# A change to a kernel

A Trainium2 kernel in raw Bass. Each change is traced through the code before it is run; then its result is given, and at the end why.

## The inputs

From the reference program:

~~~python
D_MODEL = 1024
BATCH = 1
SEQ = 512
DEPTH = 1
MIX_WIDTH = D_MODEL
DIFF_WIDTH = MIX_WIDTH // 2
RET_WIDTH = MIX_WIDTH - DIFF_WIDTH
N_DIFF_HEADS = 4
DIFF_V_DIM = DIFF_WIDTH // N_DIFF_HEADS
DIFF_QK_DIM = DIFF_V_DIM // 2
N_RET_HEADS = 4
RET_V_DIM = RET_WIDTH // N_RET_HEADS
RET_QK_DIM = RET_V_DIM // 2
DIFF_QK_COLS = N_DIFF_HEADS * 2 * DIFF_QK_DIM
RET_QK_COLS = N_RET_HEADS * RET_QK_DIM
SPLIT_SIZES = (DIFF_QK_COLS, DIFF_QK_COLS, DIFF_WIDTH, RET_QK_COLS, RET_QK_COLS, RET_WIDTH, RET_WIDTH)
SPLIT_POINTS = (512, 1024, 1536, 1792, 2048, 2560)
IN_COLS = 3072
ROPE_THETA = 500000.0
ROPE_FRACTION = 4
RET_THETA = 10000.0
Q_BLOCK = 128
RET_CHUNK = 128
N_KEYS = 128
N_EXPERTS = N_KEYS * N_KEYS
PEER_HEADS = 8
PEER_TOPK = 16
PEER_KEY_DIM = 256
PEER_TOKEN_BLOCK = 128
EPS = 1e-6
RWKV_HEAD = 64
D_RWKV = D_MODEL // 2
N_RWKV_HEADS = D_RWKV // RWKV_HEAD
DECAY_LORA = 64
AAA_LORA = 64
GATE_LORA = 160
LN_X_EPS = 64e-5
D_CONV = D_MODEL // 2
CONV_WIDTH = 3
def setup_inputs(seed=0):
    out = dict(first_inputs(seed))
    for name, value in second_inputs(seed + 1).items():
        if name != "x":
            out[name + "_2"] = value
    return out
def setup_inputs(seed=0):
    import zlib
    import numpy as np
    out = dict(_drawn_inputs(seed))
    spreads = {}
    factors = {'diff_lambda': 3.791,
     'ret_norm_g': 2.721,
     'b_gate_2': 8.0,
     'w_lora_w_2': 8.0,
     'a0_2': 5.353,
     'k_k_2': 3.568,
     'k_a_2': 3.192,
     'ln_x_w_2': 4.117,
     'ln_x_b_2': 8.0,
     'norm_xattn_2': 8.0,
     'norm_mem_2': 7.927,
     'norm_mlp_2': 6.406}
    for name, (base, spread) in spreads.items():
        noise = np.random.default_rng([zlib.crc32(name.encode()), seed]).standard_normal(out[name].shape)
        drawn = base * np.exp(spread * noise) if base else spread * noise
        out[name] = __import__('jax').numpy.asarray(drawn.astype(out[name].dtype))
    for name, factor in factors.items():
        out[name] = (out[name] * factor).astype(out[name].dtype)
    return out
~~~

## The kernel

This version passes the check below. Parts that the changes do not touch are left out, as marked.

~~~python
import math
import concourse.bass as bass
from concourse import mybir
# ... lines 4 to 9 stand in the diff
AX = mybir.AxisListType
P = 128
T = 512
TT = T // P
D = 1024
C = D // P
# ... lines 16 to 25 left out
PEER_HEADS = 8
TOPK = 16
LOWEST = -3.0e38
LISTS = 2 * PEER_HEADS
PICKS = PEER_HEADS * TOPK
# ... lines 31 to 42 left out
UP_DENSE = 2 * C
# ... lines 44 to 46 left out
H = T // 2
# ... lines 48 to 61 left out
        self.sem = ctx.enter_context(nc.semaphore(name))
# ... lines 63 to 65 left out
class Weights:
    AHEAD = 2
    def __init__(self, ctx, nc, sources, orders):
        self.nc = nc
        self.orders = orders
        self.raw = ctx.enter_context(nc.sbuf_tensor("weights_raw", [P, RING, UNIT], F32))
        self.hi = [ctx.enter_context(nc.sbuf_tensor(f"weights_hi{k}", [P, C, P], F32R)) for k in range(RING)]
        self.lo = [ctx.enter_context(nc.sbuf_tensor(f"weights_lo{k}", [P, C, P], F32R)) for k in range(RING)]
        self.loaded = [Signal(ctx, nc, f"weights_loaded{k}") for k in range(RING)]
        self.hi_ready = Signal(ctx, nc, "weights_hi_ready")
        self.lo_ready = Signal(ctx, nc, "weights_lo_ready")
# ... lines 77 to 79 left out
        self.u0 = 0
# ... lines 81 to 94 left out
    def load(self, sp, k, slot, dram, index, free=True):
        if free:
            sp.wait_ge(self.lo_ready.sem, k + (self.u0 + 1 - RING))
# ... lines 98 to 102 left out
    def load_stage(self, sp, n):
        first, last = self.u0 + RING, min(self.u0 + RING + n, self.total)
        v = first
        while v < last:
            dram, index = self.source(v)
            run = min(last - v, self.in_sequence(v))
            if run >= 2 * RING:
                with sp.Fori(0, run // RING) as i:
# ... lines 111 to 117 left out
    def hi_step(self, act, loop, k, per):
# ... lines 119 to 122 left out
        self.nc.scalar.activation(self.hi[slot][:, :, :], self.raw[:, slot, :].rearrange("p (c n) -> p c n", c=C),
                                  ACT.Copy).then_inc(self.hi_ready.sem, 1)
    def lo_step(self, eng, loop, k, per):
        slot = (self.u0 + k) % RING
        eng.wait_ge(self.hi_ready.sem, self.u0 + k + 1 if loop is None else loop * per + (self.u0 + k + 1))
        eng.tensor_tensor(self.lo[slot][:, :, :], self.raw[:, slot, :].rearrange("p (c n) -> p c n", c=C),
                                     self.hi[slot][:, :, :].bitcast(F32), ALU.subtract).then_inc(self.lo_ready.sem, 1)
    def lo_part(self, eng, loop, k, per, part, parts):
        slot = (self.u0 + k) % RING
        chunks = slice(part * C // parts, (part + 1) * C // parts)
        if part == 0:
            eng.wait_ge(self.hi_ready.sem, loop * per + (self.u0 + k + 1))
        ins = eng.tensor_tensor(self.lo[slot][:, chunks, :], self.raw[:, slot, :].rearrange("p (c n) -> p c n", c=C)[:, chunks, :],
                                self.hi[slot][:, chunks, :].bitcast(F32), ALU.subtract)
        if part == parts - 1:
            ins.then_inc(self.lo_ready.sem, 1)
    def multiply_chunk(self, pe, loop, k, per, out, acts, c):
        slot = (self.u0 + k) % RING
        if c == 0:
            pe.wait_ge(self.lo_ready.sem, loop * per + (self.u0 + k + 1))
        for n, (w, a) in enumerate(((self.hi, acts[0]), (self.hi, acts[1]), (self.lo, acts[0]))):
            mm = self.nc.tensor.matmul(out, w[slot][:, c, :], a[:, c, :], start=c == 0 and n == 0, stop=c == C - 1 and n == 2)
        return mm
    def multiply(self, pe, loop, k, per, out, acts, first=True, last=True, chunks=range(C), tokens=T, before_chunk=None):
        slot = (self.u0 + k) % RING
        pe.wait_ge(self.lo_ready.sem, self.u0 + k + 1 if loop is None else loop * per + (self.u0 + k + 1))
        hi, lo = acts
        n = 0
        for j, c in enumerate(chunks):
            if before_chunk:
                before_chunk(c)
            for w, a in ((self.hi, hi), (self.hi, lo), (self.lo, hi)):
                n += 1
                mm = self.nc.tensor.matmul(out, w[slot][:, c, :], a[:, j, 0:tokens],
                                           start=first and n == 1, stop=last and n == 3 * len(chunks))
        return mm
def build_program(nc, aps, out_t, stop=99):
# ... lines 160 to 171 left out
    with ctx:
# ... lines 173 to 176 left out
        def sb(name, shape, dt=F32, c=None, side="left"):
            name = fresh(name)
            return (c or ctx).enter_context(nc.sbuf_tensor(name, shape, dt, side=side))
        def sig(name):
            return Signal(ctx, nc, name)
        weights = Weights(ctx, nc, units, {names.index("u_conv"): CONV_ORDER, names.index("u_merge"): MERGE_ORDER})
# ... lines 183 to 187 left out
        psum = ctx.enter_context(nc.psum_tensor("psum", [P, 8, T], F32))
# ... lines 189 to 214 left out
        class Norm:
# ... lines 216 to 234 left out
            def lo_step(self, dve, c):
                self.there(dve, c)
                dve.wait_ge(pre_hi.sem, pre_hi.at(self.parts_before + c + 1))
                nc.vector.scalar_tensor_tensor(self.lo[:, c, :], self.src[:, c, 0:self.width], gains[:, self.gain, c:c + 1],
                                               self.hi[:, c, :].bitcast(F32), ALU.mult, ALU.subtract).then_inc(pre_lo.sem, 1)
# ... lines 240 to 270 left out
        class Parts:
# ... lines 272 to 275 left out
            def scalar_hi(self, act):
                for c, src, gain, other in self.parts:
                    if other is not None:
                        act.wait_ge(part_product.sem, part_product.at([part[0] for part in self.times].index(c) + 1))
                    nc.scalar.activation(self.hi[:, c, :], src, ACT.Copy, scale=gain).then_inc(pre_hi.sem, 1)
                for hi, lo, src in self.more:
                    nc.scalar.activation(hi, src, ACT.Copy).then_inc(pre_hi.sem, 1)
            def scalar_rstd(self, act):
                pass
            def vector(self, dve):
                for c, src, gain, other in self.times:
                    nc.vector.tensor_tensor(src, src, other, ALU.mult).then_inc(part_product.sem, 1)
                for n, (c, src, gain, other) in enumerate(self.parts):
                    dve.wait_ge(pre_hi.sem, pre_hi.at(n + 1))
                    nc.vector.scalar_tensor_tensor(self.lo[:, c, :], src, gain, self.hi[:, c, :].bitcast(F32),
                                                   ALU.mult, ALU.subtract).then_inc(pre_lo.sem, 1)
                for n, (hi, lo, src) in enumerate(self.more):
                    dve.wait_ge(pre_hi.sem, pre_hi.at(len(self.parts) + n + 1))
                    nc.vector.tensor_tensor(lo, src, hi.bitcast(F32), ALU.subtract).then_inc(pre_lo.sem, 1)
# ... lines 295 to 307 left out
        def linear(n, acts, evacuate, engine, tokens=T, prologue=False, norm=None, parts=None, more=(), before=None, then=None, along=None):
# ... lines 309 to 316 left out
            with ExitStack() as local, nc.Block() as block:
# ... lines 318 to 329 left out
                def evac(eng, loop, k):
                    eng.wait_ge(w.unit_done.sem, w.done(k) if loop is None else loop * RING + w.done(k))
                    evacuate(loop, k, psum[:, bank(k), 0:tokens]).then_inc(out_free.sem, 1)
# ... lines 333 to 392 left out
                def _(pe):
                    def chunk_there(c):
                        pre.chunk_there(pe, c)
                    def product(loop, k, before_chunk=None):
                        pe.wait_ge(out_free.sem, base + k + 1 if loop is None else loop * RING + (base + k + 1))
                        w.multiply(pe, loop, k, RING, psum[:, bank(k), 0:tokens], acts,
                                   tokens=tokens, before_chunk=before_chunk).then_inc(w.unit_done.sem, 1)
# ... lines 400 to 423 left out
        def scaled(dst, tokens=T):
            return lambda loop, k, bank: nc.vector.tensor_tensor(dst(at(loop, k)), bank, rstd[:, 0:tokens], ALU.mult)
# ... lines 426 to 470 left out
        def head_norm(src, average, eps, center, floor=None, products=None, finish=None, split_to=None):
            with ExitStack() as local, nc.Block() as block:
# ... lines 473 to 485 left out
                def _(act):
# ... lines 487 to 502 left out
                    if split_to:
                        for j in range(4):
                            act.wait_ge(gn_out.sem, gn_out.at(j + 1))
                            nc.scalar.activation(split_to[1][:, j, :], src[:, j, :], ACT.Copy, scale=split_to[0]).then_inc(split_hi_ready.sem, 1)
                @block.vector
                def _(dve):
                    if center:
                        for j in range(4):
                            dve.wait_ge(gn_mean.sem, gn_mean.at(j + 1))
                            nc.vector.tensor_tensor(src[:, j, :], src[:, j, :], psum[:, j, :], ALU.subtract).then_inc(gn_centred.sem, 1)
# ... lines 513 to 521 left out
                    if split_to:
                        for j in range(4):
                            dve.wait_ge(split_hi_ready.sem, split_hi_ready.at(j + 1))
                            nc.vector.scalar_tensor_tensor(split_to[2][:, j, :], src[:, j, :], split_to[0], split_to[1][:, j, :].bitcast(F32),
                                                           ALU.mult, ALU.subtract)
# ... lines 527 to 549 left out
        rest_read, gated = sig("later_projection_read"), sig("ret_gate_ready")
        average_set = sig("average_set")
        scale = DIFF_QK ** -0.5
# ... lines 553 to 568 left out
        with ExitStack() as local, nc.Block() as block:
# ... lines 570 to 584 left out
            local.close()
            mix_stack.close()
            acts_stack = ExitStack()
            ctx.enter_context(acts_stack)
            next_hi = sb("act_hi", [P, C, T], F32R, acts_stack)
# ... lines 590 to 596 stand in the diff
            queries = sb("queries", [P, LISTS, T], F32, peer_local)
            keys = sb("keys", [P, LISTS, P], F32, peer_local)
            keys_loaded = sig("keys_loaded")
            QUERY = REST + C
            free0 = out_free.base + RING
# ... lines 602 to 604 left out
            def _(sp):
# ... lines 606 to 615 left out
                sp.dma_start(iota[:, :], iota_in).then_inc(keys_loaded.sem, 16)
# ... lines 617 to 620 left out
            def _(pe):
# ... lines 622 to 629 left out
                def scores(it):
# ... lines 631 to 633 left out
                    for m in range(2):
                        rows = slice(64 * m, 64 * m + 64)
# ... lines 636 to 660 left out
                def ret_scores(it):
                    pair, kt = divmod(it, TT)
                    if it >= 2:
                        pe.wait_ge(ret_decayed.sem, 2 * (it - 1))
                    for g in range(2):
                        rows = slice(64 * g, 64 * g + 64)
                        nc.tensor.matmul(psum[:, 2 * (it % 2) + g, :], proj[rows, RK + pair, kt * P:(kt + 1) * P], proj[rows, RQ + pair, :],
# ... lines 668 to 723 left out
                for it in range(pair_steps):
                    pair, kt = divmod(it, TT)
                    if it == TT:
                        pe.wait_ge(gn_log.sem, gn_log.at(HEADS))
                    for g in range(2):
                        h = 2 * pair + g
# ... lines 730 to 771 left out
            def _(act):
# ... lines 773 to 791 left out
                def ret_copy(h):
                    act.wait_ge(ret_mixed.sem, 2 * TT * (h // 2) + 2 * (TT - 1) + h % 2 + 1)
                    nc.scalar.activation(ret_out[:, h, :], psum[:, BANK[h], :], ACT.Copy).then_inc(mixed_read.sem, 1)
# ... lines 795 to 803 left out
                def ret_hi(h):
                    act.wait_ge(part_product.sem, part_product.at(h + 1))
                    nc.scalar.activation(mix_hi[:, HEADS + h, :], ret_out[:, h, :], ACT.Copy, scale=gain_r[:, h:h + 1]).then_inc(split_hi_ready.sem, 1)
                for j in range(TURNS):
                    split(j)
                    act.wait_ge(v_turned.sem, j + 1)
                    nc.scalar.activation(proj[:, DV + j, :], psum[:, 4 + j % 2, :], ACT.Copy).then_inc(v_copied.sem, 1)
# ... lines 811 to 817 left out
                for it in range(steps):
# ... lines 819 to 822 left out
                    if it in TURN_AT:
                        j = TURN_AT.index(it)
                        act.wait_ge(v_turned.sem, TURNS + j + 1)
                        nc.scalar.activation(proj[:, RV + j, :], psum[:, 5, :], ACT.Copy).then_inc(v_copied.sem, 1)
# ... lines 827 to 829 left out
                    nc.scalar.activation(amap_t[:, h % 2, :, q * P:(q + 1) * P], psum[:, 4, :].rearrange("p (k q) -> p k q", k=TT),
                                         ACT.Copy).then_inc(turned_read.sem, 1)
# ... lines 832 to 834 left out
                    if q == TT - 1:
                        act.wait_ge(mixed.sem, h + 1)
                        nc.scalar.activation(diff_out[:, h, :], psum[:, 5, :], ACT.Copy).then_inc(mixed_read.sem, 1)
# ... lines 838 to 850 left out
                for j in range(HEADS):
                    act.wait_ge(gn_out.sem, gn_out.at(j + 1))
                    nc.scalar.activation(mix_hi[:, j, :], diff_out[:, j, :], ACT.Copy, scale=gain_d).then_inc(split_hi_ready.sem, 1)
# ... lines 854 to 856 left out
                for h in range(HEADS):
                    nc.scalar.activation(proj[:, RG + h, :], proj[:, RG + h, :], ACT.Silu).then_inc(gated.sem, 1)
# ... lines 859 to 870 left out
                def x_hi(c):
                    slab_read(act, c)
                    nc.scalar.activation(next_hi[:, c, :], x[:, c, :], ACT.Copy, scale=gains[:, 1, c:c + 1]).then_inc(pre_hi.sem, 1)
# ... lines 874 to 898 left out
            def _(dve):
# ... lines 900 to 942 left out
                nc.vector.tensor_tensor(neg_lam, small[:, 3:4], small[:, 2:3], ALU.subtract).then_inc(lam_step.sem, 1)
# ... lines 944 to 973 left out
                def centre(j):
                    dve.wait_ge(gn_mean.sem, gn_mean.at(j + 1))
                    nc.vector.tensor_tensor(ret_out[:, j, :], ret_out[:, j, :], psum[:, BANK[j], :], ALU.subtract).then_inc(gn_centred.sem, 1)
                def diff_lo(j):
                    dve.wait_ge(split_hi_ready.sem, split_hi_ready.at(j + 1))
                    nc.vector.scalar_tensor_tensor(mix_lo[:, j, :], diff_out[:, j, :], gain_d, mix_hi[:, j, :].bitcast(F32),
                                                   ALU.mult, ALU.subtract).then_inc(pre_lo.sem, 1)
# ... lines 981 to 983 left out
                def ret_gate(h):
                    dve.wait_ge(gn_out.sem, gn_out.at(HEADS + h + 1))
                    dve.wait_ge(gated.sem, h + 1)
                    nc.vector.tensor_tensor(ret_out[:, h, :], ret_out[:, h, :], proj[:, RG + h, :], ALU.mult).then_inc(part_product.sem, 1)
                def ret_lo(h):
                    dve.wait_ge(split_hi_ready.sem, split_hi_ready.at(HEADS + h + 1))
                    nc.vector.scalar_tensor_tensor(mix_lo[:, HEADS + h, :], ret_out[:, h, :], gain_r[:, h:h + 1], mix_hi[:, HEADS + h, :].bitcast(F32),
                                                   ALU.mult, ALU.subtract).then_inc(pre_lo.sem, 1)
                for it in range(pair_steps):
                    pair, kt = divmod(it, TT)
                    for g in range(2):
                        h = 2 * pair + g
# ... lines 996 to 1007 left out
                    if it == TT - 1:
                        for k in range(2):
                            w.lo_step(dve, None, REST + k + w.AHEAD, None)
# ... lines 1011 to 1027 left out
                def x_lo(c):
                    dve.wait_ge(pre_hi.sem, pre_hi.at(c + 1))
                    nc.vector.scalar_tensor_tensor(next_lo[:, c, :], x[:, c, :], gains[:, 1, c:c + 1], next_hi[:, c, :].bitcast(F32),
                                                   ALU.mult, ALU.subtract).then_inc(pre_lo.sem, 1)
                    add_squares(x_squares, x_sums, c, 4)
                for k in range(C):
                    dve.wait_ge(w.unit_done.sem, w.done(REST + k))
                    nc.vector.tensor_tensor(x[:, k, :], x[:, k, :], psum[:, k, :], ALU.add).then_inc(out_free.sem, 1)
                    w.lo_step(dve, None, REST + RING + k, None)
# ... lines 1037 to 1040 left out
                for k in range(LISTS):
                    dve.wait_ge(w.unit_done.sem, w.done(QUERY + k))
                    nc.vector.tensor_tensor(queries[:, k, :], psum[:, k % RING, :], rstd[:, :], ALU.mult).then_inc(out_free.sem, 1)
                    if k < LISTS - w.AHEAD:
                        w.lo_step(dve, None, QUERY + RING + k, None)
# ... lines 1046 to 1059 left out
        class Ups:
# ... lines 1061 to 1072 left out
            def copy(self, act, loop, k, per):
# ... lines 1074 to 1076 left out
                nc.scalar.activation(self.buffer[:, k % 2, :], psum[:, self.bank + k % 2, :], ACT.Copy).then_inc(up_copied.sem, 1)
# ... lines 1078 to 1087 left out
        gate_exp, picks_turned, picks_copied = sig("gate_exp_ready"), sig("picks_transposed"), sig("picks_copied")
# ... lines 1089 to 1091 left out
        local = peer_local
# ... lines 1093 to 1100 left out
        place = sb("best_places", [P, PICKS], U32, local)
        place_a = sb("best_first", [P, PICKS], U32, local)
        place_b = sb("best_second", [P, PICKS], U32, local)
        places = sb("best_places_f32", [P, 2, PICKS], F32, local)
        hot = sb("place_one_hot", [P, 2, PICKS, TOPK], F32, local)
# ... lines 1106 to 1115 stand in the diff
        ctx.enter_context(group_stack)
# ... lines 1117 to 1122 stand in the diff
        LOOP_UNITS = UP_DENSE * LOOP_TOKENS // T
        def turn_before(tile):
            return UP_TILE - (1 if tile == TT - 1 else 0)
# ... lines 1126 to 1133 stand in the diff
            def by_keys(eng, side):
                hot_h = hot[:, side, :, :].rearrange("p (h k) a -> p h k a", h=PEER_HEADS)
                keys_h = top_f[:, side::2, :].unsqueeze(2).to_broadcast([P, PEER_HEADS, TOPK, TOPK])
                return eng.tensor_tensor(hot_h, hot_h, keys_h, ALU.mult)
            @block.sync
            def _(sp):
# ... lines 1140 to 1143 left out
                sp.wait_ge(picks_copied.sem, TT)
# ... lines 1145 to 1149 left out
                with sp.Fori(0, T // LOOP_TOKENS) as i:
                    for u in range(LOOP_UNITS):
                        weights.load(sp, i * LOOP_UNITS + (u + RING), (weights.u0 + u) % RING, dram, i * LOOP_UNITS + (index + u + RING))
                        dense_ups.store(sp, i, u, LOOP_UNITS)
                        if (u + 1) * C % GSTEPS == 0:
                            half = u * C // GSTEPS
                            sp.wait_ge(dense_copied.sem, i * LOOP_STEPS + ((u + 1) * C + 2))
# ... lines 1157 to 1164 left out
            def _(pe):
# ... lines 1166 to 1174 left out
                def turn_picks(tile):
                    pe.wait_ge(choose.sem, CHOOSE_STEPS * (tile + 1))
                    if tile:
                        pe.wait_ge(picks_copied.sem, tile)
# ... lines 1179 to 1191 left out
                weights.u0 += TT * UP_TILE
                pe.sem_inc(dense_copied.sem, 2)
                pe.sem_inc(dense_ready.sem, HOTS)
                with pe.Fori(0, T // LOOP_TOKENS) as i:
                    for u in range(LOOP_UNITS):
# ... lines 1197 to 1208 stand in the diff
                for k in tail:
                    dense_ups.product(pe, k)
                weights.u0 -= TT * UP_TILE
            @block.scalar
            def _(act):
                def copy_scores(tile):
# ... lines 1215 to 1217 left out
                    nc.scalar.activation(scores_sb[:, tile % 2, :, :], psum[:, 0:4, :].rearrange("p b (l n) -> p (b l) n", n=P),
                                         ACT.Copy).then_inc(list_copied.sem, 1)
# ... lines 1220 to 1226 left out
                for tile in range(TT):
                    up_steps(range(tile * UP_TILE, tile * UP_TILE + 1))
                    if tile + 1 < TT:
                        copy_scores(tile + 1)
                    up_steps(range(tile * UP_TILE + 1, tile * UP_TILE + UP_EXP))
                    act.wait_ge(choose.sem, CHOOSE_STEPS * tile + 1)
# ... lines 1233 to 1240 stand in the diff
                act.sem_inc(gates_stored[1].sem, 16)
                with act.Fori(0, T // LOOP_TOKENS) as i:
                    for u in range(LOOP_UNITS):
                        half = u * C // GSTEPS
                        if u * C % GSTEPS == 0:
                            act.wait_ge(gates_stored[half].sem, i * 16 + 16)
                        weights.hi_step(act, i, u + weights.AHEAD, LOOP_UNITS)
                        for c in range(C):
# ... lines 1249 to 1255 stand in the diff
                    dense_ups.copy(act, None, k, None)
                weights.u0 -= TT * UP_TILE
            @block.gpsimd
            def _(pool):
                for tile in range(TT):
                    for k in range(tile * UP_TILE, (tile + 1) * UP_TILE):
                        if k == tile * UP_TILE + UP_EXP:
                            pool.wait_ge(first_j.sem, tile + 1)
# ... lines 1264 to 1286 stand in the diff
                    s = scores_sb[:, tile % 2, :, :]
                    for l in range(LISTS):
                        nc.vector.max(top_s[:, l, 0:8], s[:, l, :]).then_inc(top.sem, 1)
                    for l in range(LISTS):
                        dve.wait_ge(top.sem, n0 + l + 1)
# ... lines 1292 to 1302 left out
                    nc.vector.tensor_tensor(pairs, top_s[:, 0::2, :].unsqueeze(3).to_broadcast([P, PEER_HEADS, TOPK, TOPK]),
                                            top_s[:, 1::2, :].unsqueeze(2).to_broadcast([P, PEER_HEADS, TOPK, TOPK]), ALU.add).then_inc(top.sem, 1)
# ... lines 1305 to 1319 left out
                    gates = picks[:, 2, :].rearrange("p (h k) -> p h k", h=PEER_HEADS)
                    if tile:
                        dve.wait_ge(picks_turned.sem, tile)
                    nc.vector.tensor_tensor(gates, best[:, :, :], best[:, :, 0:1].to_broadcast([P, PEER_HEADS, TOPK]), ALU.subtract).then_inc(choose.sem, 1)
# ... lines 1324 to 1331 left out
                    for side, one_hots in ((1, first_j), (0, choose)):
                        nc.vector.tensor_tensor(hot[:, side, :, :], iota[:, 0:TOPK].unsqueeze(1).to_broadcast([P, PICKS, TOPK]),
                                                places[:, side, :].unsqueeze(2).to_broadcast([P, PICKS, TOPK]), ALU.is_equal).then_inc(one_hots.sem, 1)
# ... lines 1335 to 1337 left out
                    nc.vector.tensor_reduce(picks[:, 0, :], hot[:, 0, :, :], AX.X, ALU.add).then_inc(choose.sem, 1)
                    dve.wait_ge(second.sem, tile + 1)
                    nc.vector.tensor_reduce(picks[:, 1, :], hot[:, 1, :, :], AX.X, ALU.add).then_inc(choose.sem, 1)
                    dve.wait_ge(gate_exp.sem, tile + 1)
                    nc.vector.tensor_reduce(gate_sum[:, 0, :], gates, AX.X, ALU.add).then_inc(choose.sem, 1)
                    dve.wait_ge(choose.sem, m0 + 10)
                    nc.vector.reciprocal(gate_sum[:, 1, :], gate_sum[:, 0, :]).then_inc(gate_inv.sem, 1)
# ... lines 1345 to 1370 stand in the diff
        peer_stack.close()
        activated = sig("ffn_activated")
        read = sig("ffn_up_scaled")
        gated, ffn_hi, ffn_lo = sig("ffn_gated"), sig("ffn_hi_ready"), sig("ffn_lo_ready")
        gates_loaded = sig("gates_loaded")
        started = [False]
        def gates_of(g):
            return gates_dram[:, :, bass.ds(g * (C * GT), C * GT)].rearrange("b i n -> i b n")
# ... lines 1379 to 1386 left out
        def fast_tiles(stack, side):
            return (sb("token_sums_hi", [P, Q, 4, H], F32R, stack, side), sb("token_sums_lo", [P, Q, 4, H], F32R, stack, side),
                    sb("weight_sums_hi", [P, 3, Q, P], F32R, stack, side), sb("weight_sums_lo", [P, 3, Q, P], F32R, stack, side),
                    sb("weight_sums", [P, 4, Q, P], F32, stack, side))
        def feed_forward(groups, acts, function, gates, h_hi, h_lo, raw_act, raw_gated, tiles, gate_tile=None, first_group=0, following=None, preceding=None, final=None):
            w = weights
            u0, base, per = w.u0, out_free.base, 2 * C
            a0, g0, h0, r0 = activated.base, gated.base, ffn_lo.base, read.base
# ... lines 1395 to 1418 left out
            with nc.Block() as block:
                @block.sync
                def _(sp):
                    if preceding:
                        preceding.sync(sp)
                    if gates and not first_group:
                        sp.dma_start(gate_tile[:, :, :], gates_of(0)).then_inc(gates_loaded.sem, 16)
                    dram, index = w.source(u0)
                    with sp.Fori(0, groups - 1) as i:
                        for k in range(per):
                            w.load(sp, i * per + (k + RING), (u0 + k) % RING, dram, i * per + (index + k + RING))
                            if gates and k == per - RING - 1:
                                sp.wait_ge(gated.sem, i * C + (g0 + C))
# ... lines 1432 to 1449 left out
                def _(pe):
# ... lines 1451 to 1474 left out
                    def unit_part(slot, e):
                        return lambda q: (w.hi[slot][:, 2 * q + e, :], w.lo[slot][:, 2 * q + e, :])
                    def weight_sum(s):
                        return lambda q: (s_hi[:, s - 2, q, :], s_lo[:, s - 2, q, :])
                    def block_of(e, half):
                        tokens = slice(half * H, (half + 1) * H)
                        return lambda q: (h_hi[:, 2 * q + e, tokens], h_lo[:, 2 * q + e, tokens])
# ... lines 1482 to 1504 left out
                    def p3(i, p):
                        unit_ready(pe, w.lo_ready, i, units_of(p)[0])
                        product(beside(p, 1), weight_sum(4), block_of(1, 1), stop=True).then_inc(fast_product.sem, 1)
                    def p7(i, p):
                        unit_ready(pe, w.lo_ready, i, units_of(p)[1])
# ... lines 1510 to 1557 left out
                def _(act):
# ... lines 1559 to 1561 left out
                    def inner_hi_step(i, k):
                        act.wait_ge(gated.sem, i * C + (g0 + k + 1))
                        nc.scalar.activation(h_hi[:, k, :], raw(k), ACT.Copy).then_inc(ffn_hi.sem, 1)
                    def tokens_hi(i, q):
                        after(act, t_summed, TOKEN_SUMS, i, q, 4)
                        nc.scalar.activation(t_hi[:, q, :, :], raw_pair(q).rearrange("p a (h t) -> p (a h) t", h=2), ACT.Copy).then_inc(t_hi_ready.sem, 1)
                    def s1_hi(i, p):
# ... lines 1569 to 1571 left out
                        nc.scalar.activation(halves(w.hi[slot])[:, :, 0, :], s_raw[:, 0, :, :], ACT.Copy).then_inc(s_hi_ready.sem, 1)
                    def a22_hi(i, p):
# ... lines 1574 to 1576 left out
                        nc.scalar.activation(halves(w.hi[slot])[:, :, 1, :], raw_halves(slot)[:, :, 1, :], ACT.Copy).then_inc(w.hi_ready.sem, 1)
                    def sum_hi(i, p, s, product):
# ... lines 1579 to 1584 left out
                        nc.scalar.activation(s_hi[:, s - 2, :, :], s_raw[:, s - 1, :, :], ACT.Copy).then_inc(s_hi_ready.sem, 1)
# ... lines 1586 to 1653 left out
                def _(dve):
# ... lines 1655 to 1657 left out
                    def gate(i, k):
# ... lines 1659 to 1665 left out
                        nc.vector.tensor_tensor(one, one, other, ALU.mult).then_inc(gated.sem, 1)
                    def inner_lo_step(i, k):
                        dve.wait_ge(ffn_hi.sem, i * C + (g0 + k + 1))
                        nc.vector.tensor_tensor(h_lo[:, k, :], raw(k), h_hi[:, k, :].bitcast(F32), ALU.subtract).then_inc(ffn_lo.sem, 1)
                    def token_sums(i, q):
                        pair = raw_pair(q)
                        upper, lower = (pair[:, n, :].rearrange("p (h t) -> p h t", h=2) for n in range(2))
                        dve.wait_ge(ffn_lo.sem, i * C + (h0 + 2 * q + 2))
                        nc.vector.tensor_tensor(upper, pair[:, :, H:T], upper, ALU.subtract).then_inc(t_summed.sem, 1)
                        after(dve, t_summed, TOKEN_SUMS, i, q, 1)
                        nc.vector.tensor_tensor(lower[:, 1, :], lower[:, 1, :], upper[:, 0, :], ALU.subtract).then_inc(t_summed.sem, 1)
                        after(dve, t_summed, TOKEN_SUMS, i, q, 2)
                        nc.vector.tensor_tensor(lower[:, 0, :], lower[:, 0, :], lower[:, 1, :], ALU.subtract).then_inc(t_summed.sem, 1)
                    def tokens_lo(i, q):
                        dve.wait_ge(t_hi_ready.sem, i * Q + (t_hi_ready.base + q + 1))
                        nc.vector.tensor_tensor(t_lo[:, q, :, :], raw_pair(q).rearrange("p a (h t) -> p (a h) t", h=2),
                                                t_hi[:, q, :, :].bitcast(F32), ALU.subtract).then_inc(t_lo_ready.sem, 1)
# ... lines 1683 to 1686 left out
                    def sum_2(i, p):
                        after(dve, s_first, FIRST_SUMS, i, p, 1)
                        a11 = raw_halves(slots_of(p)[0])[:, :, 0, :]
                        nc.vector.tensor_tensor(s_raw[:, 1, :, :], s_raw[:, 0, :, :], a11, ALU.subtract).then_inc(s_first.sem, 1)
                    def sum_3(i, p):
                        a11, a21 = (raw_halves(slot)[:, :, 0, :] for slot in slots_of(p))
                        nc.vector.tensor_tensor(s_raw[:, 2, :, :], a11, a21, ALU.subtract).then_inc(s_summed.sem, 1)
                    def sum_4(i, p):
                        after(dve, s_first, FIRST_SUMS, i, p, 2)
                        a12 = raw_halves(slots_of(p)[0])[:, :, 1, :]
                        nc.vector.tensor_tensor(s_raw[:, 3, :, :], a12, s_raw[:, 1, :, :], ALU.subtract).then_inc(s_summed.sem, 1)
                    def a1_lo(i, p):
                        k, slot = units_of(p)[0], slots_of(p)[0]
                        unit_ready(dve, w.hi_ready, i, k)
                        nc.vector.tensor_tensor(w.lo[slot][:, :, :], w.raw[:, slot, :].rearrange("p (c n) -> p c n", c=C),
                                                w.hi[slot][:, :, :].bitcast(F32), ALU.subtract).then_inc(fast_lo.sem, 1)
# ... lines 1703 to 2175 left out
        with ExitStack() as local, nc.Block() as block:
# ... lines 2177 to 2192 left out
            def _(pe):
# ... lines 2194 to 2201 left out
                def lora_products(first):
                    for tile in range(first, first + 2):
                        tokens, j = slice(1 + tile * P, 1 + (tile + 1) * P), tile
# ... lines 2205 to 2317 left out
            def _(dve):
# ... lines 2319 to 2323 left out
                def k_steps(first):
                    pair = range(first, first + 2)
# ... lines 2326 to 2440 left out
        with ExitStack() as local, nc.Block() as block:
# ... lines 2442 to 2483 left out
            def _(pe):
# ... lines 2485 to 2497 left out
                def pair(c, n):
# ... lines 2499 to 2809 left out
        with ExitStack() as local, nc.Block() as block:
# ... lines 2811 to 2817 left out
            def _(pe):
                def act_there(c):
                    pe.wait_ge(pre_lo.sem, pre_lo.at(c + 1))
                def gates(u):
# ... lines 2822 to 2931 left out
        class Tail:
# ... lines 2933 to 2965 left out
            def lo_step(self, dve, unit):
                weights.lo_step(dve, None, unit - self.UNITS, None)
            def multiply(self, pe, unit, out, acts, chunks=range(C), first=True, last=True, more=False, tokens=T, before_chunk=None):
                hi, lo = (a[:, chunks[0]:chunks[-1] + 1, :] for a in acts)
                mm = weights.multiply(pe, None, unit - self.UNITS, None, out, (hi, lo), first=first, last=last, chunks=chunks,
                                      tokens=tokens, before_chunk=before_chunk)
# ... lines 2972 to 3416 left out
~~~

## The check

Each version is built for the chip and then run in the instruction-level simulator with its race detector on. The run must end, and the outputs must be finite and agree with the reference within bounds. A version can fail by a data race, a semaphore race, a deadlock, NaN or inf, wrong values, a read of memory that it has not written, or a refusal by the build. The simulator fills memory that was never written with NaN and refuses most reads of bytes that still belong to an earlier tile. The race detector takes semaphore waits and drains, with what follows from them, as order. Queue order serves between TensorE's matmuls and transposes, except in the row-tile case below; on another engine it does not order a compute instruction's write after an earlier compute instruction's read, whatever the distance. It also counts as data races, when nothing orders them, two engines on one PSUM bank and 32-partition quadrant, reads included; two matmuls from different row tiles of one tiling mode into one bank and quadrant; and two Pool instructions in which different Q7 cores both read or both write the same 16 partitions, the cores being counted from each operand's start partition. A wait on an engine's compute instruction covers its earlier compute instructions. Most reads of SBUF or PSUM bytes last written under another tensor's name are refused, padding included.

## Change 1, to the kernel above

~~~diff
--- before.py
+++ after.py
@@ -4,6 +4,7 @@
 from contextlib import ExitStack
 F32 = mybir.dt.float32
 F32R = mybir.dt.float32r
+F16 = mybir.dt.float16
 U32 = mybir.dt.uint32
 ALU = mybir.AluOpType
 ACT = mybir.ActivationFunctionType
@@ -590,7 +591,10 @@
             next_lo = sb("act_lo", [P, C, T], F32R, acts_stack)
             peer_stack = ExitStack()
             ctx.enter_context(peer_stack)
-            picks_t = sb("picks_t", [P, 3, T], F32, peer_stack)
+            keys_of_picks = sb("keys_of_picks", [P, 2, T], F16, peer_stack)
+            gates_t = sb("scaled_gates", [P, T], F32, peer_stack)
+            gates_hi = sb("scaled_gates_hi", [P, T], F16, peer_stack)
+            gates_lo = sb("scaled_gates_lo", [P, T], F16, peer_stack)
             iota = sb("iota", [P, P], F32, peer_stack)
             up_buffer = sb("up_products", [P, 2, T], F32, peer_stack)
             peer_local = ExitStack()
@@ -1106,10 +1110,9 @@
         picks = sb("picks", [P, 3, PICKS], F32, local)
         gate_sum = sb("gate_sum", [P, 2, PEER_HEADS], F32, local)
         peer_local.close()
-        hot1_ready, hot2_ready, dense_ready, dense_copied = (sig(n) for n in ("first_one_hots_ready", "gated_one_hots_ready", "dense_gates_ready", "dense_gates_copied"))
-        iota_placed = sig("iota_in_psum")
-        places_of_keys = psum[:, 7, 0:P]
-        hot2_raw, hot2_gated = sig("odd_second_one_hots_ready"), sig("odd_second_one_hots_gated")
+        hot1_ready, hot2_ready, dense_ready, dense_copied = (sig(n) for n in ("first_one_hots_ready", "second_one_hots_gated_hi", "dense_gates_ready", "dense_gates_copied"))
+        tables_ready = sig("gate_tables_ready")
+        hot2_raw, hot2_gated = sig("second_one_hots_ready"), sig("second_one_hots_gated_lo")
         gates_stored = [sig(f"gates_stored{k}") for k in range(2)]
         ups_loaded = sig("up_group_loaded")
         group_stack = ExitStack()
@@ -1117,6 +1120,8 @@
         group = sb("up_group", [P, C, T], F32, group_stack, "right")
         QUAD = 4
         HOTS = 4
+        OCT = 2 * QUAD
+        GATE_SCALE = 2.0 ** 15
         GSTEPS = GT // QUAD
         LOOP_TOKENS = 2 * GT
         LOOP_STEPS = LOOP_TOKENS // QUAD
@@ -1126,8 +1131,10 @@
         def load_ups(sp, g):
             sp.dma_start(group[:, :, :], ups_dram[bass.ds(g * C, C)].rearrange("c p t -> p c t")).then_inc(ups_loaded.sem, 16)
         with ExitStack() as local, nc.Block() as block:
-            hot1 = [sb("hot1", [P, QUAD, P], F32, local) for _ in range(HOTS)]
-            hot2 = [sb("hot2", [P, QUAD, P], F32, local) for _ in range(HOTS)]
+            hot1 = [sb("hot1", [P, QUAD, P, 2], F16, local) for _ in range(HOTS // 2)]
+            hot2_hi = [sb("hot2_hi", [P, QUAD, P, 2], F16, local) for _ in range(HOTS // 2)]
+            hot2_lo = [sb("hot2_lo", [P, QUAD, P, 2], F16, local) for _ in range(HOTS // 2)]
+            key_pairs = sb("key_pairs", [P, P, 2], F16, local)
             stage = sb("gates_stage", [P, 2, N_KEYS, GT], F32, local)
             tail = range(UP_DENSE, UP_DENSE + UP_TAIL)
             ups, dense_ups = Ups(TT * UP_TILE, 5, up_buffer), Ups(UP_DENSE + UP_TAIL, 5, up_buffer)
@@ -1197,12 +1204,15 @@
                         dense_ups.free_bank(pe, i, u, LOOP_UNITS)
                         for c in range(C):
                             n, k = u * C + c, c % 2
-                            pe.wait_ge(hot1_ready.sem, i * LOOP_STEPS + (n + 1))
-                            gated_hots = hot2_gated if k else hot2_ready
-                            pe.wait_ge(gated_hots.sem, i * (LOOP_STEPS // 2) + (n // 2 + 1))
+                            if k == 0:
+                                for s in (hot1_ready, hot2_ready, hot2_gated):
+                                    pe.wait_ge(s.sem, i * (LOOP_STEPS // 2) + (n // 2 + 1))
                             pe.wait_ge(dense_copied.sem, i * LOOP_STEPS + (n + 1))
                             for t in range(QUAD):
-                                mm = nc.tensor.matmul(psum[:, k, t * P:(t + 1) * P], hot1[c % HOTS][:, t, :], hot2[c % HOTS][:, t, :], start=True, stop=True)
+                                pair, side = (k * QUAD + t) // 2, t % 2
+                                first = hot1[n // 2 % 2][:, pair, :, side]
+                                nc.tensor.matmul(psum[:, k, t * P:(t + 1) * P], first, hot2_hi[n // 2 % 2][:, pair, :, side], start=True, stop=False)
+                                mm = nc.tensor.matmul(psum[:, k, t * P:(t + 1) * P], first, hot2_lo[n // 2 % 2][:, pair, :, side], start=False, stop=True)
                             mm.then_inc(dense_ready.sem, 1)
                             mm = weights.multiply_chunk(pe, i, u, LOOP_UNITS, psum[:, dense_ups.bank + u % 2, :], (act_hi, act_lo), c)
                         mm.then_inc(weights.unit_done.sem, 1)
@@ -1233,8 +1243,10 @@
                     nc.scalar.activation(picks[:, 2, :], picks[:, 2, :], ACT.Exp).then_inc(gate_exp.sem, 1)
                     up_steps(range(tile * UP_TILE + UP_EXP, tile * UP_TILE + turn_before(tile)))
                     act.wait_ge(picks_turned.sem, tile + 1)
-                    nc.scalar.activation(picks_t[:, :, tile * P:(tile + 1) * P], psum[:, 4, 0:3 * P].rearrange("p (r t) -> p r t", r=3),
-                                         ACT.Copy).then_inc(picks_copied.sem, 1)
+                    tokens = slice(tile * P, (tile + 1) * P)
+                    nc.scalar.activation(keys_of_picks[:, :, tokens], psum[:, 4, 0:2 * P].rearrange("p (r t) -> p r t", r=2), ACT.Copy)
+                    nc.scalar.activation(gates_t[:, tokens], psum[:, 4, 2 * P:3 * P], ACT.Copy, scale=GATE_SCALE)
+                    nc.scalar.activation(gates_hi[:, tokens], psum[:, 4, 2 * P:3 * P], ACT.Copy, scale=GATE_SCALE).then_inc(picks_copied.sem, 1)
                     up_steps(range(tile * UP_TILE + turn_before(tile), (tile + 1) * UP_TILE))
                 weights.u0 += TT * UP_TILE
                 act.sem_inc(gates_stored[0].sem, 16)
@@ -1249,7 +1261,8 @@
                             n = u * C + c
                             act.wait_ge(dense_ready.sem, i * LOOP_STEPS + (n + HOTS + 1))
                             nc.scalar.activation(stage[:, half, :, n % GSTEPS * QUAD:(n % GSTEPS + 1) * QUAD],
-                                                 psum[:, c % 2, :].rearrange("p (t j) -> p j t", t=QUAD), ACT.Copy).then_inc(dense_copied.sem, 1)
+                                                 psum[:, c % 2, :].rearrange("p (t j) -> p j t", t=QUAD), ACT.Copy,
+                                                 scale=1.0 / GATE_SCALE).then_inc(dense_copied.sem, 1)
                         dense_ups.copy(act, i, u, LOOP_UNITS)
                 for k in tail:
                     weights.hi_step(act, None, k + weights.AHEAD, None)
@@ -1264,23 +1277,13 @@
                             by_keys(nc.gpsimd, 1).then_inc(second.sem, 1)
                         weights.lo_step(pool, None, k + weights.AHEAD, None)
                 weights.u0 += TT * UP_TILE
-                with pool.Fori(0, T // LOOP_TOKENS) as i:
-                    for n in range(LOOP_STEPS):
-                        if n % C in (2, 4, 6):
-                            weights.lo_part(pool, i, n // C + weights.AHEAD, LOOP_UNITS, n % C // 2 - 1, 3)
-                        if n % 2:
-                            pool.wait_ge(hot2_raw.sem, i * (LOOP_STEPS // 2) + (n // 2 + 1))
-                            hot = hot2[n % HOTS]
-                            nc.gpsimd.tensor_tensor(hot[:, :, :], hot[:, :, :],
-                                                    picks_t[:, 2, bass.ds(i * LOOP_TOKENS + n * QUAD, QUAD)].unsqueeze(2).to_broadcast([P, QUAD, P]),
-                                                    ALU.mult).then_inc(hot2_gated.sem, 1)
                 for k in tail:
+                    pool.wait_ge(weights.lo_ready.sem, weights.u0 + k + weights.AHEAD)
                     weights.lo_step(pool, None, k + weights.AHEAD, None)
                 weights.u0 -= TT * UP_TILE
             @block.vector
             def _(dve):
                 dve.wait_ge(keys_loaded.sem, 32)
-                nc.vector.tensor_copy(places_of_keys, iota[:, :]).then_inc(iota_placed.sem, 1)
                 for tile in range(TT):
                     n0 = TOP_STEPS * tile
                     dve.wait_ge(list_copied.sem, tile + 1)
@@ -1345,26 +1348,31 @@
                     dve.wait_ge(gate_inv.sem, tile + 1)
                     nc.vector.tensor_tensor(gates, gates, gate_sum[:, 1, :].unsqueeze(2).to_broadcast([P, PEER_HEADS, TOPK]), ALU.mult).then_inc(choose.sem, 1)
                 weights.u0 += TT * UP_TILE
-                dve.wait_ge(iota_placed.sem, 1)
                 dve.wait_ge(picks_copied.sem, TT)
-                def one_hots(hot, r, i, n):
-                    return nc.vector.tensor_tensor(hot[:, :, :], places_of_keys.unsqueeze(1).to_broadcast([P, QUAD, P]),
-                                                   picks_t[:, r, bass.ds(i * LOOP_TOKENS + n * QUAD, QUAD)].unsqueeze(2).to_broadcast([P, QUAD, P]),
-                                                   ALU.is_equal)
-                def gated_one_hots(hot, i, n):
-                    for t in range(QUAD):
-                        token = i * LOOP_TOKENS + (n * QUAD + t)
-                        ins = nc.vector.tensor_scalar(hot[:, t, :], places_of_keys, picks_t[:, 1, bass.ds(token, 1)], picks_t[:, 2, bass.ds(token, 1)],
-                                                      ALU.is_equal, ALU.mult)
-                    return ins
+                nc.vector.tensor_copy(key_pairs[:, :, :], iota[:, :].unsqueeze(2).to_broadcast([P, P, 2])).then_inc(tables_ready.sem, 1)
+                nc.vector.tensor_tensor(gates_lo[:, :], gates_t[:, :], gates_hi[:, :], ALU.subtract).then_inc(tables_ready.sem, 1)
+                dve.wait_ge(tables_ready.sem, 2)
+                def by_pair(values):
+                    return values.rearrange("p (q e) -> p q e", e=2).unsqueeze(2).to_broadcast([P, QUAD, P, 2])
+                def tokens_of(i, m):
+                    return bass.ds(i * LOOP_TOKENS + m * OCT, OCT)
+                def one_hots(hot, r, i, m):
+                    return nc.vector.tensor_tensor(hot[:, :, :, :], key_pairs[:, :, :].unsqueeze(1).to_broadcast([P, QUAD, P, 2]),
+                                                   by_pair(keys_of_picks[:, r, tokens_of(i, m)]), ALU.is_equal)
+                def gated(out, hot, gates, i, m):
+                    return nc.vector.tensor_tensor(out[:, :, :, :], hot[:, :, :, :], by_pair(gates[:, tokens_of(i, m)]), ALU.mult)
                 with dve.Fori(0, T // LOOP_TOKENS) as i:
-                    for n in range(LOOP_STEPS):
-                        dve.wait_ge(dense_ready.sem, i * LOOP_STEPS + (n + 1))
-                        one_hots(hot1[n % HOTS], 0, i, n).then_inc(hot1_ready.sem, 1)
-                        if n % 2:
-                            one_hots(hot2[n % HOTS], 1, i, n).then_inc(hot2_raw.sem, 1)
-                        else:
-                            gated_one_hots(hot2[n % HOTS], i, n).then_inc(hot2_ready.sem, 1)
+                    for m in range(LOOP_STEPS // 2):
+                        first, hi, lo = hot1[m % 2], hot2_hi[m % 2], hot2_lo[m % 2]
+                        dve.wait_ge(dense_ready.sem, i * LOOP_STEPS + 2 * (m + 1))
+                        one_hots(lo, 1, i, m).then_inc(hot2_raw.sem, 1)
+                        one_hots(first, 0, i, m).then_inc(hot1_ready.sem, 1)
+                        dve.wait_ge(hot2_raw.sem, i * (LOOP_STEPS // 2) + (m + 1))
+                        gated(hi, lo, gates_hi, i, m).then_inc(hot2_ready.sem, 1)
+                        gated(lo, lo, gates_lo, i, m).then_inc(hot2_gated.sem, 1)
+                        if m % (C // 2) == 1:
+                            dve.wait_ge(weights.lo_ready.sem, i * LOOP_UNITS + (weights.u0 + m // (C // 2) + weights.AHEAD))
+                            weights.lo_step(dve, i, m // (C // 2) + weights.AHEAD, LOOP_UNITS)
                 weights.u0 -= TT * UP_TILE
         weights.u0 += TT * UP_TILE
         weights.u0 += UP_DENSE + UP_TAIL
~~~

### Trace

1. The hunks in order:
   - `F16` is added.
   - `picks_t` becomes `keys_of_picks` (F16), `gates_t` (F32), `gates_hi` and `gates_lo` (F16).
   - Semaphores: `iota_placed` and the PSUM copy `places_of_keys` in bank 7 go, `tables_ready` comes.
   - `OCT = 8` and `GATE_SCALE = 2.0 ** 15` are added.
   - `hot1`, `hot2_hi`, `hot2_lo` become two F16 buffers each of `[P, QUAD, P, 2]`, and `key_pairs` is added.
   - TensorE: three waits per two steps, and a hi and a lo matmul per token into banks 0 and 1.
   - ScalarE: three copies out of bank 4 per tile, and `scale=1.0 / GATE_SCALE` on the dense copy.
   - Pool: its loop goes, and the tail gets a `lo_ready` wait.
   - VectorE: tables, eight-token one-hots, two gated products, and `weights.lo_step` inside the loop.

2. Space. Old picks: 3·512·4 = 6144 bytes. New: 2048 + 2048 + 1024 + 1024 = 6144. Old hots: 8 buffers of 2048 = 16384. New: 6 of 2048 plus 512 = 12800. The total shrinks, so this closes.

3. Picks. The three activations read bank 4, and only the last has `.then_inc(picks_copied.sem, 1)`. Could the next transpose overwrite bank 4 under the first two? `pe.wait_ge(picks_copied.sem, tile)` waits on the third, and a wait on an engine's compute instruction covers its earlier compute instructions. The outputs are three different tensors. VectorE reads them after `dve.wait_ge(picks_copied.sem, TT)`. This closes.

4. Values. Keys 0 to 127 are exact in fp16. A gate is an exponential divided by its sum, at most 1, so the scaled gate is at most 32768, below fp16's largest 65504. `gates_lo` holds the remainder. Both products multiply a 0/1 by an fp16 value, so they are exact. The copy divides by 2^15. No overflow is found.

5. Tables. `key_pairs` reads `iota` after `dve.wait_ge(keys_loaded.sem, 32)`, as the removed copy did. `gates_lo` and `key_pairs` are read after `dve.wait_ge(tables_ready.sem, 2)`. Their two increments come from one engine and the wait needs both.
   Does a new buffer overlay tiles of the closed `peer_local` still in use? The first writes follow `picks_copied` at TT, which follows the last transpose. That transpose follows `choose` at CHOOSE_STEPS·TT, so VectorE's own earlier reads are covered as well.

6. Shapes. `by_pair` takes eight tokens: `[P, 8]` to `[P, 4, 2]` to `[P, 4, 1, 2]`, broadcast to `[P, 4, 128, 2]`. The key table becomes `[P, 1, 128, 2]`, broadcast likewise. Three free dimensions are what the `pairs` instruction already carries.
   For k = 1, t = 3: pair = 7 // 2 = 3, side 1, which is token 7. For k = 0, t = 0: pair 0, side 0. The mapping is right. Each matmul operand is a 128-element fp16 row with step 2 and an aligned start, in SBUF.

7. PSUM bits. The hi matmul has `start=True, stop=False`, and the lo one follows at once on the same 128 columns with `start=False`. The Trainium skill's PSUM page says a start clears the bits of the whole bank and quadrants, not the data. The next token's start therefore clears bits only after this token's sum is complete. This closes.

8. Dense semaphores. TensorE adds 4 to `dense_ready` before the loop. VectorE waits `2 * (m + 1)`: m = 0 needs 2 and m = 1 needs 4, both met by the 4. m = 2 needs 6, that is steps 0 and 1 done, which read buffer 0. The last trip m = LOOP_STEPS/2 − 1 needs i·LOOP_STEPS + LOOP_STEPS, so steps up to four before that trip's end are done, just those that used the buffer two m earlier.
   TensorE at even n waits for n // 2 + 1 on all three signals. The odd step uses the same group. Buffer reuse is ordered against TensorE.

9. Weight splitting. In the loop VectorE splits unit u0 + u + 2 at m = 4u + 1, after waiting for `lo_ready` at u0 + u + 2, the count of all earlier units. Pool's last split before the loop is unit u0 + 1, which gives exactly u0 + 2 when u = 0. The tail's first wait is u0 + UP_DENSE + 2, VectorE's last increment. Increments by the two engines are thus chained, and no semaphore race shows.
   Could this hang? `hi_step` for u + 2 is issued by ScalarE after it finishes unit u − 1. Unit u − 1 needs one-hot groups up to 4u − 1, issued before m = 4u + 1. No cycle follows from the printed waits. The waits inside `hi_step` and the definitions of RING and GT are left out.

10. The VectorE body, taken at i = 0, m = 0, with `lo` being `hot2_lo[0]`:
   - `one_hots(lo, 1, i, m).then_inc(hot2_raw.sem, 1)` writes lo.
   - `one_hots(first, 0, i, m)` writes hot1.
   - `dve.wait_ge(hot2_raw.sem, ... (m + 1))` waits for 1, so the raw one-hots have landed. The read after write is ordered.
   - `gated(hi, lo, gates_hi, i, m).then_inc(hot2_ready.sem, 1)` reads all 2048 bytes of lo in every partition and writes hi.
   - `gated(lo, lo, gates_lo, i, m).then_inc(hot2_gated.sem, 1)` writes those same 2048 bytes.

11. Is the last write ordered after the read by the instruction before it? The read signals `hot2_ready`, and only TensorE waits on that. VectorE has no wait or drain between the two `gated` calls, and the `hot2_raw` wait stands ahead of both. What remains is queue order, and the check states that on an engine other than TensorE this does not order a write after an earlier read.
   The Trainium skill's VectorE page describes the DRAIN after each op as a start-to-start gap and not a data-visibility fence, so it supplies no order either. The second instruction's own read of lo, in place, is not the trouble. The trouble is the other instruction's read. This is an unordered pair on lo, met on the first trip and on each of the others.

12. Other same-engine pairs. `one_hots(lo)` at m = 2 overwrites what `gated` read at m = 0. It waits for `dense_ready` at 6, which TensorE raises only after both `hot2_ready` and `hot2_gated` reached 1, so that is ordered. Removing `places_of_keys` takes away a bank 7 reader and adds none. Pool's removed gating had one wait, `hot2_raw`, and VectorE has taken it over.

13. Weighing. Shapes, space, values, counts and the split hand-over all close on printed lines. One fault stands: `gated(lo, lo, ...)` writes `hot2_lo[m % 2]` while the preceding VectorE instruction's read of it is ordered by nothing the detector accepts. It holds on every schedule and comes in the first loop trip, so the forecast is a data race in SBUF.

Verdict before the run: it fails with a data race (chance of passing: 7 in 100).

### Result

The version passed the check. It also gave the right result on a Trainium2 chip.

## Why change 1 passed

A near version failed with a semaphore race:

~~~text
SemaphoreRace: DVE (I-6741) increments semaphore 105:weights_lo_ready from 90 to 91 and is not ordered after PE (I-4566)'s wait for it >= 89, which can be met by Pool (I-5782) (incremented it to 89) and also by this update: on hardware the wait may pass after either.
~~~

From that version to this one:

~~~diff
--- before.py
+++ after.py
@@ -1279,4 +1279,5 @@
                 weights.u0 += TT * UP_TILE
                 for k in tail:
+                    pool.wait_ge(weights.lo_ready.sem, weights.u0 + k + weights.AHEAD)
                     weights.lo_step(pool, None, k + weights.AHEAD, None)
                 weights.u0 -= TT * UP_TILE
@@ -1371,4 +1372,5 @@
                         gated(lo, lo, gates_lo, i, m).then_inc(hot2_gated.sem, 1)
                         if m % (C // 2) == 1:
+                            dve.wait_ge(weights.lo_ready.sem, i * LOOP_UNITS + (weights.u0 + m // (C // 2) + weights.AHEAD))
                             weights.lo_step(dve, i, m // (C // 2) + weights.AHEAD, LOOP_UNITS)
                 weights.u0 -= TT * UP_TILE
~~~

The place shown to be fragile is `weights.lo_ready`, which Pool raises before and after the dense loop and VectorE raises inside it. In the near version VectorE's increment from 90 to 91 was ordered neither after PE's wait for 89 nor after the increments which that wait counted, so that wait could be met by Pool's increment to 89 or by VectorE's.

The numbers fit `weights.u0` = 88 in the loop (likely; its value is not printed). The first dense `multiply_chunk` then waits for 89, Pool's last split before the loop gives 90, and VectorE's first gives 91. The added `dve.wait_ge(weights.lo_ready.sem, ...)` asks for 90 there, so Pool's increments come first. The tail's `pool.wait_ge` asks for u0 + UP_DENSE + 2, VectorE's last value. The deciding rule, one threshold met by two unordered increments, comes from the message.

`gated(hi, lo, ...)` followed by `gated(lo, lo, ...)` has no printed wait between them, yet the run reports no race. Read literally, the check's rule predicts one; what the detector accepted is not shown. On the chip, both instructions walk `lo` with one pattern, and the VectorE page says a next op normally starts after the pipe empties, though one that is not held starts earlier. The chip's right result agrees but proves no general rule.

The trace in hindsight. Step 11 went wrong. It took the missing wait after `gated(hi, lo, gates_hi, i, m)` as a certain race. The pair and the missing wait are real, but it assumed the check's sentence covers two adjacent instructions that walk the same `lo` in the same order, the later one reading it too. The printed calls show that identical pattern; no printed line states an exemption, so the code argued for less certainty, not for a proven pass.

Step 11 also set aside the DRAIN's start-to-start gap because the DRAIN is no visibility fence. That warning concerns a read after a write, whereas the pair here is a write after a read. Step 13's "on every schedule" overstated the case.

Step 9 was sound: it derived u0 + 2 for VectorE's first wait and u0 + UP_DENSE + 2 for Pool's tail, the two waits that the near version lacked.

To carry over. When splitting work on one counting semaphore moves from one engine to another and back, check at both hand-overs that the new engine's increments are ordered after the old one's, for example by a wait for the count it left, or after the waits that count the old one's. Treat a same-engine, same-pattern in-place write after a read as a doubt to weigh, not as a certain race.
